# A change to a kernel

A Trainium2 kernel in raw Bass. Each change is traced through the code before it is run; then its result is given, and at the end why.

## The inputs

From the reference program:

~~~python
D_MODEL = 1024
BATCH = 1
SEQ = 256
DEPTH = 2
CHUNK = 64
N_MIXERS = 2
N_A = (DEPTH + 1) // 2
N_B = DEPTH // 2
NORM_EPS = 1e-6
MLA_HEADS = 8
QK_NOPE = 128
QK_ROPE = 64
QK_HEAD = QK_NOPE + QK_ROPE
V_HEAD = 128
Q_LORA = 384
KV_LORA = 256
ROPE_BASE = 10000.0
Q_BLOCK = 128
LRU_WIDTH = D_MODEL
LRU_HEADS = 8
LRU_BLOCK = LRU_WIDTH // LRU_HEADS
CONV_WIDTH = 4
LRU_C = 8.0
DENSE_FF = 2816
N_EXPERTS = 8
TOP_K = 2
EXPERT_FF = 3584
MAX_POS_OFFSET = 8192
kernel_name = "hybrid_mla_rglru_moe_stream_encoder"
~~~

The reference program's inputs, by name, type and shape:

~~~text
x: float32 [1, 256, 1024]
positions: int32 [1, 256]
norm_mix: float32 [2, 1024]
norm_ffn: float32 [2, 1024]
mla_w_in: float32 [1, 1024, 704]
mla_g_qa: float32 [1, 384]
mla_w_qb: float32 [1, 384, 1536]
mla_g_kva: float32 [1, 256]
mla_w_kvb: float32 [1, 256, 2048]
mla_g_qn: float32 [1, 192]
mla_g_kn: float32 [1, 192]
mla_w_o: float32 [1, 1024, 1024]
lru_w_in: float32 [1, 1024, 2048]
lru_b_in: float32 [1, 2048]
lru_conv_w: float32 [1, 4, 1024]
lru_conv_b: float32 [1, 1024]
lru_w_gate_a: float32 [1, 8, 128, 128]
lru_b_gate_a: float32 [1, 8, 128]
lru_w_gate_i: float32 [1, 8, 128, 128]
lru_b_gate_i: float32 [1, 8, 128]
lru_lambda: float32 [1, 1024]
lru_w_out: float32 [1, 1024, 1024]
lru_b_out: float32 [1, 1024]
ffn_w1: float32 [1, 1024, 2816]
ffn_w3: float32 [1, 1024, 2816]
ffn_w2: float32 [1, 2816, 1024]
moe_w_router: float32 [1, 1024, 8]
moe_b_router: float32 [1, 8]
moe_w1: float32 [1, 8, 1024, 3584]
moe_w3: float32 [1, 8, 1024, 3584]
moe_w2: float32 [1, 8, 3584, 1024]
~~~

## The kernel

This version passes the check below. Parts that the changes do not touch are left out, as marked.

~~~python
from contextlib import ExitStack
import numpy as np
import concourse.bass as bass
from concourse import mybir
ALU = mybir.AluOpType
ACT = mybir.ActivationFunctionType
AX = mybir.AxisListType
F32 = mybir.dt.float32
F32R = mybir.dt.float32r
I32 = mybir.dt.int32
U32 = mybir.dt.uint32
P = 128
BANK = 512
# ... lines 14 to 30 left out
class Region:
    def __init__(self, nc, base, size):
        self.nc, self.base, self.at, self.end = nc, base, base, base + size
    def take(self, name, shape, dtype=F32):
        size = 4 * int(np.prod(shape[1:]))
        tensor = self.nc.alloc_sbuf_tensor_at(name, shape, dtype, offset=self.at)
        self.at += (size + 31) // 32 * 32
        assert self.at <= self.end, (name, self.at, self.end)
        return tensor
    def skip(self, size):
        part = Region(self.nc, self.at, size)
        self.at += size
        assert self.at <= self.end
        return part
class Chain:
    def __init__(self, engine, sem):
        self.engine, self.sem, self.count = engine, sem, 0
# ... lines 48 to 55 left out
def encoder_trunk(nc, x, positions, norm_mix, norm_ffn, mla_w_in, mla_g_qa, mla_w_qb, mla_g_kva,
# ... lines 57 to 60 left out
    _, SEQ, D = x.shape
    TT = SEQ // P
    KD = D // P
# ... lines 64 to 86 left out
    U_Q = [add((0, rows_of(w_qb, 0, KQ, slice(i * BANK, (i + 1) * BANK)))) for i in range(3)]
# ... lines 88 to 91 left out
    U_F1, U_F3, U_F2 = {}, {}, {}
    for s in range(FSTEPS + 1):
        cols = slice(s * 256, (s + 1) * 256)
        if s < FSTEPS:
            U_F1[s] = add((0, rows_of(ffn_w1[0], 0, KD, cols)))
# ... lines 97 to 108 left out
    CHUNK = 2 * BANK
    MCOLS = [(c, min(CHUNK, EFF - c)) for c in range(0, EFF, CHUNK)]
    MSTEPS = len(MCOLS)
    assert EFF % BANK == 0 and MCOLS[-1][1] == BANK and D == CHUNK and E % GROUP == 0
# ... lines 113 to 120 left out
            for name, table in (("w1", M_W1), ("w3", M_W3)):
                for j in range(KD // n):
                    table[t, j] = len(body_units)
                    body_units.append((name, j * n, n, c0, w))
        if t:
            c0, w = MCOLS[t - 1]
            for j in range(w // (2 * P)):
                M_W2[t - 1, j] = len(body_units)
                body_units.append(("w2", c0 // P + 2 * j, 2, 0, D))
    N_BODY = len(body_units)
    UPS = [KD // (UNIT // w) for c0, w in MCOLS]
    DOWNS = [w // (2 * P) for c0, w in MCOLS]
    TURN_AT = [M_W1[t + 1, 1 if UPS[t + 1] > 2 else 0] for t in range(MSTEPS - 1)] + [M_W2[MSTEPS - 2, 1]]
    assert N_BODY % RAW_SLOTS == 0 and N_BODY % MOE_AHEAD == 0 and AHEAD < HI_SLOTS
    OCC = N_BODY // RAW_SLOTS
    order = ([N_ATT % ATT_SLOTS] + list(range(ATT_SLOTS, RAW_SLOTS))
             + [(N_ATT + i) % ATT_SLOTS for i in range(1, ATT_SLOTS)])
    FAR_SLOTS = RAW_SLOTS - ATT_SLOTS
    KEPT = LSTEPS - 1
    def slot_of(g):
        if g < N_ATT:
            return g % ATT_SLOTS
        return order[(g - N_ATT if g < N_PRE else g - N_ATT + KEPT) % RAW_SLOTS]
    landed_at, count = [], [0] * RAW_SLOTS
    for g, parts in enumerate(units):
        count[slot_of(g)] += 16 * len(parts)
        landed_at.append(count[slot_of(g)])
    for g in range(N_PRE, N_PRE + MOE_AHEAD):
        landed_at.append(count[slot_of(g)] + 16)
        width.append(UNIT)
# ... lines 151 to 158 stand in the diff
    w_hi = [Region(nc, hi_region.base + (i - N_PRE) % HI_SLOTS * UNIT * 4, UNIT * 4).take(f"w_hi{i}", [P, UNIT], F32R)
            for i in range(HI_SLOTS)]
    raw = [Region(nc, raw_region.base + i * UNIT * 4, UNIT * 4).take(f"w_raw{i}", [P, UNIT])
           for i in range(RAW_SLOTS)]
    w_lo = [Region(nc, raw_region.base + i * UNIT * 4, UNIT * 4).take(f"w_lo{i}", [P, UNIT], F32R)
            for i in range(RAW_SLOTS)]
    ident = sbuf.take("ident", [P, P])
    rows = sbuf.take("vector_rows", [P, P])
    lam = [sbuf.take(f"lam{i}", [P, LRU_HEADS]) for i in range(6)]
    cols = sbuf.take("vector_cols", [P, P])
    ones = sbuf.take("ones", [P, P])
    before = sbuf.take("before", [P, P])
    slot_ids = sbuf.take("slot_ids", [P, 2 * P])
    expert_ids = sbuf.take("expert_ids", [P, E])
    w_router = sbuf.take("w_router", [P, KD, E])
    b_router = sbuf.take("b_router", [P, E])
    sumsq = sbuf.take("sumsq", [P, 8])
    rstd = sbuf.take("rstd", [P, 8])
    minus_half = sbuf.take("minus_half", [P, 16])
    rank = sbuf.take("rank", [P, TT, E])
    gates = sbuf.take("gates", [P, TT, E])
    keys, keys_down, key_at = sbuf.take("keys", [P, E]), sbuf.take("keys_down", [P, E]), sbuf.take("key_at", [P, E], U32)
    top_keys = sbuf.take("top_keys", [P, E], I32)
    top_experts = sbuf.take("top_experts", [P, E], I32)
    slot_gate = sbuf.take("slot_gate", [P, 1])
    decay = sbuf.take("decay", [P, 2, LRU_HEADS])
    def over(base, size):
        return Region(nc, base, size)
    m = over(mid.base, 18432)
    trig = [m.take(f"trig{i}", [P, TT, HALF]) for i in range(4)]
    m = over(mid.base + 8192, 18432 - 8192)
    xn = m.take("x_normed", [P, TT, D])
    m = over(mid.base, 18432)
    kr = m.take("k_rope", [P, TT, HEADS, ROPE])
    qr = m.take("q_rope", [P, TT, HEADS, ROPE])
    rope_t = [m.take(f"rope_t{i}", [P, TT, HEADS, HALF]) for i in range(4)]
    junk = over(mid.base + 8192, 8192).take("squares", [P, UNIT])
    m = over(mid.base, 18432)
# ... lines 197 to 202 stand in the diff
    lc_lo = m.take("lru_lo", [P, 2, SEQ], F32R)
    homes = [m.at] + [raw_region.base + slot_of(N_PRE - RAW_SLOTS + s) * UNIT * 4 for s in range(KEPT)]
    xc, ra, iu, tm, ly_hi, ly_lo = [], [], [], [], [], []
    for s, home in enumerate(homes):
        m = over(home, UNIT * 4)
        for bufs, name in ((xc, "xb_conv"), (ra, "r_then_a"), (iu, "i_then_y"), (tm, "t_then_mult")):
            bufs.append(m.take(f"{name}{s}", [P, 2, SEQ]))
        ly_hi.append(over(home + 2048, 2048).take(f"lru_y_hi{s}", [P, 2, SEQ], F32R))
        ly_lo.append(over(home + 6144, 2048).take(f"lru_y_lo{s}", [P, 2, SEQ], F32R))
    a_squared = gate = xc
    m = over(mid.base, 18432)
    rx = m.take("router_x", [P, TT, D])
    rxT = m.take("router_xT", [P, KD, SEQ])
    rsm = [m.take(f"router_small{i}", [P, TT, 8]) for i in range(10)]
    ridx = m.take("router_idx", [P, TT, 8], U32)
    m = over(mid.base, 18432)
    selT = m.take("select_T", [P, SEQ], F32R)
    e_h = m.take("expert_h", [P, CHUNK])
    hT_hi = m.take("expert_hT_hi", [P, CHUNK], F32R)
    hT_lo = m.take("expert_hT_lo", [P, CHUNK], F32R)
    m = over(hi_region.base + MOE_AHEAD * UNIT * 4, (HI_SLOTS - MOE_AHEAD) * UNIT * 4)
    in_hi = m.take("expert_in_hi", [P, KD, GROUP * P], F32R)
    in_lo = m.take("expert_in_lo", [P, KD, GROUP * P], F32R)
    sel = m.take("select", [P, TT, GROUP * P], F32R)
    y_hi = [m.take("expert_out_hi0", [P, BANK], F32R)]
    y_lo = [m.take("expert_out_lo0", [P, BANK], F32R)]
    m = over(mid.base + 18432 - 4096, 4096)
    y_hi.append(m.take("expert_out_hi1", [P, BANK], F32R))
    y_lo.append(m.take("expert_out_lo1", [P, BANK], F32R))
    far = over(raw_region.base + ATT_SLOTS * UNIT * 4, (RAW_SLOTS - ATT_SLOTS) * UNIT * 4)
    hcat_at = far.at
    hcat = far.take("hcat", [P, TT, CAT])
    lat_at = far.at
# ... lines 236 to 240 left out
    qT_at = far.at
    qT = far.take("qT_nope", [P, HEADS, SEQ])
    act_junk = over(qT_at, 8192).take("act_squares", [P, UNIT])
# ... lines 244 to 254 left out
    krT = over(hcat_at, 5632).take("kT_rope", [P, HEADS // 2, SEQ])
    q_junk = over(lat_at, 6144).take("q_squares", [P, HEADS * QK_HEAD])
    soft = over(lat_at, 10240)
# ... lines 258 to 278 left out
    with ctx:
        ps = ctx.enter_context(nc.psum_tensor("ps", [P, 8, BANK], F32))
        def sem(name):
            return ctx.enter_context(nc.semaphore(name))
        raw_landed = [sem(f"raw_landed{i}") for i in range(RAW_SLOTS)]
        hi_ready = sem("hi_ready")
        lo_ready = sem("lo_ready")
        unit_used = sem("unit_used")
        trig_ready = sem("trig_ready")
        mix_landed = sem("mix_landed")
        x_landed, vec_landed, small_landed, pos_landed = (
            sem("x_landed"), sem("vec_landed"), sem("small_landed"), sem("pos_landed"))
        const_ready = sem("const_ready")
        rows_turned = sem("rows_turned")
        cols_ready = sem("cols_ready")
        sq_act, sq_dve = sem("sq_act"), sem("sq_dve")
        rstd_ready = sem("rstd_ready")
        xn0_ready, xn_ready = sem("xn0_ready"), sem("xn_ready")
        xn_turned = sem("xn_turned")
        act_hi_ready, act_lo_ready = sem("act_hi_ready"), sem("act_lo_ready")
        sum_ready = sem("sum_ready")
        res_ready = sem("res_ready")
        cat_ready = sem("cat_ready")
        cat_sq = sem("cat_sq")
        lat_rstd, lat_turned = sem("lat_rstd"), sem("lat_turned")
        lat_hi_ready, lat_lo_ready = sem("lat_hi_ready"), sem("lat_lo_ready")
        kv0_copied, kv1_copied, q_copied = sem("kv0_copied"), sem("kv1_copied"), sem("q_copied")
        kn0_scaled = sem("kn0_scaled")
        head_sq, head_sq_act, head_rstd = sem("head_sq"), sem("head_sq_act"), sem("head_rstd")
        kq_normed, kq_turned = sem("kq_normed"), sem("kq_turned")
        kqT_act, kqT_dve = sem("kqT_act"), sem("kqT_dve")
        scores_ready, smax_ready, exp_ready = sem("scores_ready"), sem("smax_ready"), sem("exp_ready")
        probs_ready, probs_turned, probsT_ready = (
            sem("probs_ready"), sem("probs_turned"), sem("probsT_ready"))
# ... lines 313 to 318 stand in the diff
        gate_ready, sig_ready, at_ready, v_ready, mult_ready = (
            sem("gate_ready"), sem("sig_ready"), sem("at_ready"), sem("v_ready"), sem("mult_ready"))
        y_ready, y_hi_ready, y_lo_ready = sem("y_ready"), sem("y_hi_ready"), sem("y_lo_ready")
        lam_exp, lam_ready = sem("lam_exp"), sem("lam_ready")
        w_gained = sem("w_gained")
        gain_rows, rx_ready, rx_turned, rxT_ready = (
            sem("gain_rows"), sem("rx_ready"), sem("rx_turned"), sem("rxT_ready"))
        tok_hi_ready, tok_lo_ready = sem("tok_hi_ready"), sem("tok_lo_ready")
        logits_ready, top_ready, top_exp, mask_ready, ranks_ready, routed = (
            sem("logits_ready"), sem("top_ready"), sem("top_exp"), sem("mask_ready"),
            sem("ranks_ready"), sem("routed"))
        sel_ready, gathered, selT_turned = sem("sel_ready"), sem("gathered"), sem("selT_turned")
        in_hi_ready, in_lo_ready = sem("in_hi_ready"), sem("in_lo_ready")
        y_lo_split, y_zeroed = sem("y_lo_split"), sem("y_zeroed")
        selT_ready, gate_col_ready = sem("selT_ready"), sem("gate_col_ready")
        silu_ready, h_ready = sem("silu_ready"), sem("h_ready")
        h_turned, hT_hi_ready, hT_lo_ready = sem("h_turned"), sem("hT_hi_ready"), sem("hT_lo_ready")
        out_hi_ready = sem("out_hi_ready")
        scattered = sem("scattered")
        keys_sorted = sem("keys_sorted")
        dve_own, pool_own, out_sem = sem("dve_own"), sem("pool_own"), sem("out_sem")
        R_PRE = 3 * 2 * TT
        block = ctx.enter_context(nc.Block())
        def experts(engine, body, prologue=None, last=None, extra=None):
            if prologue:
                prologue()
            for p in range(E // GROUP - 1 if last else E // GROUP):
                body(p * GROUP, p * GROUP, 0)
            if last:
                last(E - GROUP, E - GROUP, 0)
            engine.wait_ge(keys_sorted, 1)
# ... lines 350 to 360 left out
        TURNS = sum(w // BANK for _, w in MCOLS)
        IN_BANKS = KD * GROUP * P // BANK
# ... lines 363 to 375 left out
        def _(sp):
# ... lines 377 to 379 left out
            for g, parts in enumerate(units):
                if g <= N_ATT:
                    if g >= ATT_SLOTS:
                        sp.wait_ge(unit_used, g - ATT_SLOTS + 1)
                elif g <= N_ATT + FAR_SLOTS:
                    sp.wait_ge(pv_ready, HEADS)
                else:
                    sp.wait_ge(unit_used, g - RAW_SLOTS + 1)
                for c0, src in parts:
                    n, w = src.shape[1], src.shape[2]
                    dst = raw[slot_of(g)][:, c0:c0 + n * w].rearrange("p (k n) -> p k n", k=n)
                    sp.dma_start(dst, src).then_inc(raw_landed[slot_of(g)], 16)
            def one_pass(base, d, e):
                one = slice(e, e + 1) if isinstance(e, int) else bass.ds(e, 1)
                w1, w3, w2 = (w[0, one] for w in (moe_w1, moe_w3, moe_w2))
                for u, (name, k0, n, c0, w) in enumerate(body_units):
                    src = {"w1": w1, "w3": w3, "w2": w2}[name][:, k0 * P:(k0 + n) * P, c0:c0 + w]
                    slot = slot_of(N_PRE + u)
                    dst = raw[slot][:, :].rearrange("p (k n) -> p k n", k=n)
                    if isinstance(base, int) and base + d * N_BODY + u < RAW_SLOTS:
                        sp.wait_ge(unit_used, min(N_PRE + u - RAW_SLOTS + KEPT + 1, N_PRE))
                    else:
                        sp.wait_ge(unit_used, base + (d * N_BODY + N_PRE + u - RAW_SLOTS + 1))
                    sp.dma_start(dst, src.rearrange("o (k p) n -> p (o k) n", p=P)).then_inc(raw_landed[slot], 16)
            def body(n, e, off):
                base = held(sp, n * N_BODY)
                for d in range(GROUP):
                    one_pass(base, d, e + d)
# ... lines 408 to 410 left out
            for i in range(TT):
                for b in range(2):
                    at = slice(b * BANK, (b + 1) * BANK)
                    sp.wait_ge(res_ready, sp.snap(done * 4 + (R_PRE + 2 * i + b + 1)))
                    sp.dma_start(out[0, i * P:(i + 1) * P, at], res[:, i, at]).then_inc(out_sem, 16)
            sp.wait_ge(out_sem, 16 * 2 * TT)
        @block.gpsimd
        def _(pool):
            own = Chain(pool, pool_own)
            def power(dst, src, n, scale, bias, done):
                own.link(pool.tensor_scalar(dst, src, scale, bias, ALU.mult, ALU.add))
                pool.tensor_tensor(dst, dst, minus_half[:, 0:n], ALU.pow).then_inc(done, 1)
# ... lines 423 to 428 left out
            pool.affine_select(out=ident[:], in_=ident[:], compare_op=ALU.not_equal, fill=1.0,
                               base=0, pattern=[[-1, P]], channel_multiplier=1).then_inc(const_ready, 1)
# ... lines 431 to 446 left out
            own.step(pool.affine_select(out=before[:], in_=before[:], compare_op=ALU.is_gt, fill=0.0,
                                        base=0, pattern=[[1, P]], channel_multiplier=-1))
            own.step(pool.memset(mask[0:P // 2, P // 2:P], NEG))
            own.step(pool.iota(slot_ids[:], pattern=[[1, 2 * P]], base=0, channel_multiplier=0,
                               allow_small_or_imprecise_dtypes=True))
            own.step(pool.iota(expert_ids[:], pattern=[[1, E]], base=0, channel_multiplier=0,
# ... lines 453 to 478 left out
        def _(pe):
            def product(dst, a, b, start, stop):
                pe.matmul(dst, a[0], b[0], start=start, stop=False)
                pe.matmul(dst, a[0], b[1], start=False, stop=False)
                return pe.matmul(dst, a[1], b[0], start=False, stop=stop)
            def parts(pair, *index):
                return tuple(t[index] for t in pair)
            acts = (act_hi, act_lo)
            def token_block(k, i):
                return tuple(t[:, k * SEQ + i * P:k * SEQ + (i + 1) * P] for t in acts)
            def tokens(k):
                return tuple(t[:, k * SEQ:(k + 1) * SEQ] for t in acts)
            def cols_of(g, c0, n):
                return tuple(t[:, c0:c0 + n] for t in split_ap(g))
# ... lines 493 to 512 left out
            for j, g in enumerate(U_WIN):
                use(g)
                for kk in range(2):
                    k = 2 * j + kk
                    pe.wait_ge(act_lo_ready, k + 1)
                    for i in range(TT):
                        for c in range(2):
                            w = CAT // 2
                            ins = product(ps[:, 2 * i + c, 0:w], token_block(k, i),
                                          cols_of(g, kk * CAT + c * w, w), k == 0, k == KD - 1)
                ins.then_inc(unit_used, 1)
# ... lines 524 to 534 left out
            for j, g in enumerate(U_KV):
# ... lines 536 to 538 left out
                for i in range(TT):
                    for c in range(2):
                        for k in range(KKV):
                            ins = product(ps[:, 4 * j + 2 * i + c, :],
                                          parts(lat, slice(None), KQ + k, slice(i * P, (i + 1) * P)),
                                          cols_of(g, k * 1024 + c * BANK, BANK), k == 0, k == KKV - 1)
                ins.then_inc(unit_used, 1)
            for j, g in enumerate(U_Q):
                use(g)
                for i in range(TT):
                    pe.wait_ge(kv1_copied if j == 1 else kv0_copied, 2 * i + (6 if j == 2 else 2))
                    for k in range(KQ):
                        ins = product(ps[:, 2 * j + i, :],
                                      parts(lat, slice(None), k, slice(i * P, (i + 1) * P)),
                                      cols_of(g, k * BANK, BANK), k == 0, k == KQ - 1)
                ins.then_inc(unit_used, 1)
# ... lines 555 to 557 left out
            for b in range(12):
                bank = (6 + b) % 8
# ... lines 560 to 566 left out
                for kk in range(2):
                    for i in range(TT):
# ... lines 569 to 578 left out
                        ins = pe.transpose(ps[:, bank, kk * SEQ + i * P:kk * SEQ + (i + 1) * P], src, ident[:])
# ... lines 580 to 582 left out
            def scores(h):
                if h >= 4:
                    pe.wait_ge(exp_ready, 2 * (h - 3))
                for i in range(TT):
                    dst = ps[:, h % 4, i * P:i * P + (i + 1) * P]
                    pe.matmul(dst, qT[:, h, i * P:(i + 1) * P], kT[:, h, 0:(i + 1) * P],
                              start=True, stop=False)
                    pe.matmul(dst, qrT[:, h, i * P:(i + 1) * P], krT[:, h // 2, 0:(i + 1) * P],
# ... lines 591 to 607 left out
                          start=True, stop=False)
                pe.matmul(ps[:, 6 + h % 2, P:SEQ], vt[:, 1, h, :], prT[h % 2][:, SEQ:3 * P],
                          start=False, stop=True).then_inc(pv_ready, 1)
            for h in range(HEADS + 3):
                if h < HEADS:
                    scores(h)
                if 2 <= h < HEADS + 2:
                    turn_probs(h - 2)
                if h >= 3:
                    values(h - 3)
            def into_residual(g, chunk_parts, first, last):
                use(g)
                if last:
                    for i in range(TT):
                        for c in range(2):
                            for kk in range(2):
                                ins = product(ps[:, 2 * i + c, :], chunk_parts(kk, i),
                                              cols_of(g, kk * D + c * BANK, BANK), first and kk == 0, kk == 1)
                            ins.then_inc(unit_used if (i, c) == (TT - 1, 1) else sum_ready, 1)
                    return
                for kk in range(2):
                    for i in range(TT):
                        a = chunk_parts(kk, i)
                        for c in range(2):
                            ins = product(ps[:, 2 * i + c, :], a, cols_of(g, kk * D + c * BANK, BANK),
                                          first and kk == 0, False)
                ins.then_inc(unit_used, 1)
            for j, g in enumerate(U_WO):
                pe.wait_ge(o_lo_ready, 2 * j + 2)
                into_residual(g, lambda kk, i: token_block(2 * j + kk, i), j == 0, j == 3)
            turn_norm(1)
# ... lines 639 to 649 stand in the diff
                if s == 0:
                    pe.wait_ge(res_ready, 4)
                into_residual(U_F2[s], lambda kk, i: (f_hi[:, kk * SEQ + i * P:kk * SEQ + (i + 1) * P],
                                                      f_lo[:, kk * SEQ + i * P:kk * SEQ + (i + 1) * P]),
                              s == 0, s == FSTEPS - 1)
            for s in range(FSTEPS + 1):
# ... lines 656 to 667 stand in the diff
                use(g)
                for c in range(2):
                    for k in range(KD):
                        if g == U_X[0] and c == 0:
                            pe.wait_ge(act_lo_ready, 2 * KD + k + 1)
                        ins = product(ps[:, bank, c * SEQ:(c + 1) * SEQ],
                                      cols_of(g, k * 256 + c * P, P), tokens(k), k == 0, k == KD - 1)
                if counted:
                    ins.then_inc(unit_used, 1)
            def lru_out(s):
                pe.wait_ge(y_lo_ready, s + 1)
                into_residual(U_O[s], lambda kk, i: (ly_hi[s][:, kk, i * P:(i + 1) * P], ly_lo[s][:, kk, i * P:(i + 1) * P]),
                              False, s == LSTEPS - 1)
            def lru_gates(s, done, count):
                if s == 0:
                    use(U_GA)
                pe.wait_ge(sig_ready, 4 * s)
                pe.wait_ge(xc_lo_ready, s + 1)
                for a in range(2):
                    for c in range(2):
                        ins = product(ps[:, 6 + a, c * SEQ:(c + 1) * SEQ],
                                      cols_of(U_GA, (a * LRU_HEADS + 2 * s + c) * P, P),
                                      (lc_hi[:, c, :], lc_lo[:, c, :]), True, True)
                ins.then_inc(done, count)
            def bias_rows():
                pe.wait_ge(res_ready, 8)
                for i in range(TT):
                    for k in range(KD):
                        bias = ident[:, R_BO + k:R_BO + k + 1].to_broadcast([P, P])
                        pe.matmul(ps[:, 2 * i + k // 4, k % 4 * P:(k % 4 + 1) * P], bias, rows[:],
                                  start=k % 4 == 0, stop=False)
# ... lines 699 to 717 left out
            lru_gates(3, unit_used, 2)
# ... lines 719 to 751 left out
            def gather(base, s_base):
                pe.wait_ge(sel_ready, s_base + GROUP * TT)
                per = BANK // (GROUP * P)
                for k in range(KD):
                    for j, src in enumerate((act_hi, act_lo)):
# ... lines 757 to 762 left out
            def scatter(base, number):
                pe.wait_ge(selT_ready, number)
                for i in range(TT):
                    for b in range(2):
                        pe.wait_ge(y_lo_split, base + (b + 1))
# ... lines 768 to 771 left out
            def one_pass(bases, d, e, kind):
# ... lines 773 to 793 left out
                def up(table, t, first_bank):
                    c0, w = MCOLS[t]
                    for j in range(UPS[t]):
# ... lines 797 to 801 left out
                        for k in range(nk):
                            kk = k0 + k
                            a = (in_hi[:, kk, col:col + P], in_lo[:, kk, col:col + P])
                            for b in range(w // BANK):
                                ins = product(ps[:, first_bank + b, :], a, cols_of(N_PRE + u, k * w + b * BANK, BANK),
                                              kk == 0, kk == KD - 1)
                        ins.then_inc(unit_used, 1)
# ... lines 809 to 815 left out
                def down(t):
                    for j in range(DOWNS[t]):
# ... lines 818 to 820 left out
                        for k in range(2):
                            c = 2 * j + k
                            for b in range(2):
                                ins = product(ps[:, 4 + b, :], (hT_hi[:, c * P:(c + 1) * P], hT_lo[:, c * P:(c + 1) * P]),
                                              cols_of(N_PRE + u, k * D + b * BANK, BANK),
                                              t == 0 and c == 0, t == MSTEPS - 1 and c == 3)
                        ins.then_inc(unit_used, 1)
                        if u == TURN_AT[MSTEPS - 1]:
                            turn(MSTEPS - 1)
                            if kind == "next":
                                gather(g_base + KD * GROUP * P // BANK, gs_base + GROUP * TT)
# ... lines 832 to 851 left out
            def group(n, e, off, kind):
                bases = pass_bases(pe, n, False)
                for d in range(GROUP):
                    one_pass(bases, d, e + d, "mid" if d < GROUP - 1 else kind)
# ... lines 856 to 859 left out
        def _(act):
            split = [0]
            def hi(g):
# ... lines 863 to 865 left out
                if g >= HI_SLOTS:
                    act.wait_ge(unit_used, g - HI_SLOTS + 1)
# ... lines 868 to 878 left out
            def norm_hi(i, gain):
                for k in range(KD):
                    act.wait_ge(xn_turned, 4 * i + k // 2 + 1)
                    act.activation(act_hi[:, k * SEQ:(k + 1) * SEQ], ps[:, 4 + k // 2, k % 2 * SEQ:(k % 2 + 1) * SEQ],
# ... lines 883 to 888 left out
            act.wait_ge(unit_used, U_WIN[-1] + 1)
# ... lines 890 to 911 left out
            def copy_kv(j):
                act.wait_ge(unit_used, U_KV[j] + 1)
# ... lines 914 to 920 left out
            def head_squares(which, src, width, squares):
                for h in range(HEADS):
                    act.activation(squares[:, h * width:(h + 1) * width], src[:, 0, h, :], ACT.Square,
                                   accum_out=ssh[:, which, h:h + 1]).then_inc(head_sq_act, 1)
# ... lines 925 to 931 left out
            for j in range(3):
                hi(9 + j)
                act.wait_ge(unit_used, U_Q[j] + 1)
                for i in range(TT):
                    q_flat = qn[:, i, :, :].rearrange("p h d -> p (h d)")
                    act.activation(q_flat[:, j * BANK:(j + 1) * BANK], ps[:, 2 * j + i, :], ACT.Copy,
# ... lines 938 to 944 left out
            for b in range(0, 12, 2):
                bank = (6 + b) % 8
                act.wait_ge(kq_turned, b + 1)
                src = ps[:, bank, :].rearrange("p (a t) -> p a t", a=2)
# ... lines 949 to 959 left out
                    act.activation(qrT[ROPE:P, h + 1:h + 4:2, :], src[ROPE:P], ACT.Copy).then_inc(kqT_act, 1)
            def exps(h):
                act.wait_ge(smax_ready, h + 1)
                if h >= 4:
                    act.wait_ge(probs_turned, h - 3)
                for i in range(TT):
                    at = slice(i * P, i * P + (i + 1) * P)
                    act.activation(pr[h % 4][:, at], ps[:, h % 4, at], ACT.Exp, bias=smax[:, h, i:i + 1],
                                   scale=rsh[:, 1, i * HEADS + h:i * HEADS + h + 1],
                                   accum_out=ssum[:, h, i:i + 1]).then_inc(exp_ready, 1)
            def probs_T(h):
                act.wait_ge(probs_turned, h + 1)
                if h >= 2:
                    act.wait_ge(pv_ready, h - 1)
                act.activation(prT[h % 2][:], ps[:, 4 + h % 2, 0:3 * P], ACT.Copy).then_inc(probsT_ready, 1)
            def head_hi(h):
                act.wait_ge(pv_ready, h + 1)
                act.activation(act_hi[:, h * SEQ:(h + 1) * SEQ], ps[:, 6 + h % 2, 0:SEQ],
                               ACT.Copy).then_inc(o_hi_ready, 1)
            for h in range(HEADS + 3):
                if h < HEADS:
                    exps(h)
                if 2 <= h < HEADS + 2:
                    probs_T(h - 2)
                if h >= 3:
                    head_hi(h - 3)
            for g in range(12, 17):
                hi(g)
            norm_squares(1)
            norm_apply(1)
# ... lines 990 to 998 stand in the diff
            hi(N_ATT + AHEAD)
            f_gate(0)
            hi(N_ATT + AHEAD + 1)
            f_split(0)
            act.wait_ge(lam_ready, 1)
            act.activation(lam[1][:], lam[0][:], ACT.Exp).then_inc(lam_exp, 1)
            for s in range(1, FSTEPS):
                hi(U_F1[s] + AHEAD)
                f_gate(s)
                hi(U_F1[s] + AHEAD + 1)
                f_split(s)
                hi(U_F1[s] + AHEAD + 2)
            norm_squares(2)
            norm_apply(2)
            norm_hi(2, R_MIX + KD)
            def x_work(s):
                act.wait_ge(unit_used, U_X[s] + 1)
                if s:
                    act.wait_ge(conv_ready, 2 * s)
                for c in range(2):
                    b = R_BIN + KD + 2 * s + c
                    act.activation(xpad[:, c, 3:3 + SEQ], ps[:, 4 + s % 2, c * SEQ:(c + 1) * SEQ], ACT.Identity,
                                   bias=cols[:, b:b + 1]).then_inc(xb_ready, 1)
            def conv_hi(s):
                act.wait_ge(conv_ready, 2 * (s + 1))
                act.activation(lc_hi[:], xc[s][:], ACT.Copy).then_inc(xc_hi_ready, 1)
            def sigmoids(s):
                if s < LSTEPS - 1:
                    act.wait_ge(gates_done, s + 1)
                else:
                    act.wait_ge(unit_used, U_G[0] + 1)
                for a, dst in enumerate((ra[s], iu[s])):
                    for c in range(2):
                        b = (R_BA, R_BI)[a] + 2 * s + c
                        act.activation(dst[:, c, :], ps[:, 6 + a, c * SEQ:(c + 1) * SEQ], ACT.Sigmoid,
# ... lines 1034 to 1045 left out
            def gelu(s):
                act.wait_ge(unit_used, U_G[s] + 1)
# ... lines 1048 to 1096 left out
            for i in range(TT):
                act.wait_ge(rx_ready, 2 * (i + 1))
                act.activation(act_hi[:, i * D:(i + 1) * D], rx[:, i, :], ACT.Copy).then_inc(tok_hi_ready, 1)
# ... lines 1100 to 1102 left out
            def take_in(base):
                per = BANK // (GROUP * P)
                for b in range(IN_BANKS):
                    act.wait_ge(gathered, base + (b + 1))
                    act.activation(in_hi[:, per * b:per * (b + 1), :], ps[:, b, :].rearrange("p (k t) -> p k t", k=per),
                                   ACT.Copy).then_inc(in_hi_ready, 1)
            def one_pass(bases, d, l_base, kind):
                u_base, t_base, v_base, h_base, s_base, n, g_base, gs_base = bases
                u0, t0, v0, h0 = d * N_BODY + N_PRE, d * MSTEPS, d * TURNS, d * 2
                def hi_of(u):
# ... lines 1113 to 1115 left out
                    act.wait_ge(unit_used, u_base + (u0 + u - MOE_AHEAD + 1))
                    act.activation(w_hi[hi_slot(N_PRE + u)][:], raw[slot][:], ACT.Copy).then_inc(hi_ready, 1)
                def silu(t):
                    w = MCOLS[t][1]
                    act.wait_ge(unit_used, u_base + (u0 + M_W1[t, UPS[t] - 1] + 1))
                    act.activation(e_h[:, 0:w], ps[:, 0:w // BANK, :].rearrange("p b n -> p (b n)"),
                                   ACT.Silu).then_inc(silu_ready, 1)
                def turned(t):
                    for b in range(MCOLS[t][1] // BANK):
                        act.wait_ge(h_turned, v_base + (v0 + 2 * t + b + 1))
                        act.activation(hT_hi[:, b * BANK:(b + 1) * BANK], ps[:, 6 + b, :], ACT.Copy).then_inc(hT_hi_ready, 1)
# ... lines 1127 to 1146 left out
                if kind in ("mid", "next"):
                    for u in range(MOE_AHEAD - 1):
                        hi_of(N_BODY + u)
                act.wait_ge(unit_used, u_base + (u0 + N_BODY))
# ... lines 1151 to 1154 left out
                if kind in ("mid", "next"):
# ... lines 1156 to 1159 left out
            def group(n, e, off, kind):
                bases, l_base = pass_bases(act, n, False), held(act, n * (16 * OCC))
                for d in range(GROUP):
                    one_pass(bases, d, l_base, "mid" if d < GROUP - 1 else kind)
# ... lines 1164 to 1167 left out
        def _(dve):
# ... lines 1169 to 1187 left out
            def norm_lo(i, gain):
                for k in range(KD):
                    dve.wait_ge(act_hi_ready, KD * i + k // 2 * 2 + 2)
                    at = slice(k * SEQ, (k + 1) * SEQ)
                    dve.scalar_tensor_tensor(out=act_lo[:, at], in0=ps[:, 4 + k // 2, k % 2 * SEQ:(k % 2 + 1) * SEQ],
                                             scalar=cols[:, gain + k:gain + k + 1], in1=act_hi[:, at].bitcast(F32),
# ... lines 1194 to 1236 left out
            def rope(x1, x2, o1, o2, shape, done=None):
                t = [r[:][tuple(slice(0, n) for n in shape)] for r in rope_t]
                c = cos[:].unsqueeze(2).to_broadcast(shape)
                s = sin[:].unsqueeze(2).to_broadcast(shape)
                for dst, a, b in ((t[0], x1, c), (t[1], x2, s), (t[2], x1, s), (t[3], x2, c)):
                    own.step(dve.tensor_tensor(dst, a, b, ALU.mult))
# ... lines 1243 to 1253 left out
            def copy_kv(j):
                dve.wait_ge(unit_used, U_KV[j] + 1)
# ... lines 1256 to 1290 left out
            for b in range(1, 12, 2):
                bank = (6 + b) % 8
# ... lines 1293 to 1299 left out
                src = ps[:, bank, :].rearrange("p (a t) -> p a t", a=2)
# ... lines 1301 to 1312 left out
            def score_max(h):
                dve.wait_ge(scores_ready, h + 1)
                for i in range(TT):
                    own.step(dve.tensor_reduce(smax[:, h, i:i + 1], ps[:, h % 4, i * P:i * P + (i + 1) * P], AX.X, ALU.max))
# ... lines 1317 to 1319 left out
            def normalise(h):
                dve.wait_ge(exp_ready, 2 * h + 2)
                own.link(dve.reciprocal(sinv[:, h, :], ssum[:, h, :]))
                for i in range(TT):
                    at = slice(i * P, i * P + (i + 1) * P)
                    dve.tensor_scalar(pr[h % 4][:, at], pr[h % 4][:, at], sinv[:, h, i:i + 1], None,
                                      ALU.mult).then_inc(probs_ready, 1)
            def head_lo(h):
                dve.wait_ge(o_hi_ready, h + 1)
                at = slice(h * SEQ, (h + 1) * SEQ)
                dve.tensor_tensor(act_lo[:, at], ps[:, 6 + h % 2, 0:SEQ], act_hi[:, at].bitcast(F32),
                                  ALU.subtract).then_inc(o_lo_ready, 1)
            dve.wait_ge(head_rstd, 2)
            for h in range(HEADS + 3):
                if h < HEADS:
                    score_max(h)
                if 1 <= h <= HEADS:
                    normalise(h - 1)
                if h >= 3:
                    head_lo(h - 3)
            def add_residual(last_unit, n):
                for i in range(TT):
                    for c in range(2):
                        if (i, c) == (TT - 1, 1):
                            dve.wait_ge(unit_used, last_unit + 1)
                        else:
                            dve.wait_ge(sum_ready, 3 * n + 2 * i + c + 1)
                        at = slice(c * BANK, (c + 1) * BANK)
                        dve.tensor_tensor(res[:, i, at], res[:, i, at], ps[:, 2 * i + c, :], ALU.add).then_inc(res_ready, 1)
            for g in range(12, 17):
                lo(g)
            add_residual(U_WO[-1], 0)
            norm_scale(1)
# ... lines 1353 to 1367 stand in the diff
            for k in range(KD):
                r = R_FFN + KD + k
                dve.tensor_scalar(w_router[:, k, :], w_router[:, k, :], cols[:, r:r + 1], None,
                                  ALU.mult).then_inc(w_gained, 1)
            absl, z, d, w, w2, acc = lam
            lam_cols = cols[:, R_LAM:R_LAM + LRU_HEADS]
            own.link(dve.tensor_scalar(d[:], lam_cols, -1.0, None, ALU.mult))
            dve.tensor_tensor(absl[:], lam_cols, d[:], ALU.min).then_inc(lam_ready, 1)
            dve.wait_ge(lam_exp, 1)
            own.link(dve.tensor_scalar(d[:], z[:], 2.0, None, ALU.add))
            own.link(dve.reciprocal(d[:], d[:]))
            own.link(dve.tensor_tensor(w[:], z[:], d[:], ALU.mult))
            own.link(dve.tensor_tensor(w2[:], w[:], w[:], ALU.mult))
            own.link(dve.memset(acc[:], 2.0 / 19))
            for k in range(17, 0, -2):
                own.link(dve.tensor_tensor(acc[:], acc[:], w2[:], ALU.mult))
                own.link(dve.tensor_scalar(acc[:], acc[:], 2.0 / k, None, ALU.add))
            own.link(dve.tensor_tensor(acc[:], acc[:], w[:], ALU.mult))
            own.link(dve.tensor_scalar(d[:], cols[:, R_LAM:R_LAM + LRU_HEADS], 0.0, None, ALU.min))
            own.link(dve.tensor_tensor(d[:], d[:], acc[:], ALU.subtract))
            own.step(dve.tensor_scalar(decay[:, 0, :], d[:], -8.0, None, ALU.mult))
# ... lines 1389 to 1394 stand in the diff
                    lo(U_F1[s] + AHEAD + 2)
            add_residual(U_F2[FSTEPS - 1], 1)
            norm_scale(2)
            norm_apply(2)
            norm_lo(2, R_MIX + KD)
            lo(U_F1[FSTEPS - 1] + AHEAD + 2)
            own.link(dve.memset(xpad[:, :, 0:3], 0.0))
            def conv(s):
                dve.wait_ge(xb_ready, 2 * (s + 1))
                for c in range(2):
                    h = 2 * s + c
                    def tap(j):
                        return cols[:, R_CW + j * KD + h:R_CW + j * KD + h + 1]
                    own.step(dve.tensor_scalar(xc[s][:, c, :], xpad[:, c, 0:SEQ], tap(0), cols[:, R_CB + h:R_CB + h + 1],
                                               ALU.mult, ALU.add))
                own.settle()
                for j in range(1, 4):
                    for c in range(2):
                        h = 2 * s + c
                        w_j = cols[:, R_CW + j * KD + h:R_CW + j * KD + h + 1]
                        ins = dve.scalar_tensor_tensor(out=xc[s][:, c, :], in0=xpad[:, c, j:j + SEQ], scalar=w_j,
                                                       in1=xc[s][:, c, :], op0=ALU.mult, op1=ALU.add)
                        ins.then_inc(conv_ready, 1) if j == 3 else own.step(ins)
                    own.settle()
            def conv_lo(s):
                dve.wait_ge(xc_hi_ready, s + 1)
                dve.tensor_tensor(lc_lo[:], xc[s][:], lc_hi[:].bitcast(F32), ALU.subtract).then_inc(xc_lo_ready, 1)
            def gated(s):
                dve.wait_ge(sig_ready, 4 * (s + 1))
                own.step(dve.tensor_tensor(iu[s][:], iu[s][:], xc[s][:], ALU.mult))
            def scale_of(s):
# ... lines 1426 to 1483 left out
            for i in range(TT):
                for c in range(2):
                    at = slice(c * BANK, (c + 1) * BANK)
                    dve.scalar_tensor_tensor(out=rx[:, i, at], in0=res[:, i, at], scalar=rstd[:, i:i + 1],
                                             in1=ps[:, 4 + c, :], op0=ALU.mult, op1=ALU.mult).then_inc(rx_ready, 1)
            for i in range(TT):
                dve.wait_ge(tok_hi_ready, i + 1)
                at = slice(i * D, (i + 1) * D)
                dve.tensor_tensor(act_lo[:, at], rx[:, i, :], act_hi[:, at].bitcast(F32),
# ... lines 1493 to 1531 left out
            def take_in(base):
                per = BANK // (GROUP * P)
                for b in range(IN_BANKS):
                    dve.wait_ge(in_hi_ready, base + (b + 1))
                    at = slice(per * b, per * (b + 1))
                    dve.tensor_tensor(in_lo[:, at, :], ps[:, b, :].rearrange("p (k t) -> p k t", k=per),
                                      in_hi[:, at, :].bitcast(F32), ALU.subtract).then_inc(in_lo_ready, 1)
            def add_scattered(base):
                for i in range(TT):
                    for b in range(2):
                        dve.wait_ge(scattered, base + (2 * i + b + 1))
                        at = slice(b * BANK, (b + 1) * BANK)
                        dve.tensor_tensor(res[:, i, at], res[:, i, at], ps[:, 2 + 2 * i + b, :],
                                          ALU.add).then_inc(res_ready, 1)
            def one_pass(bases, d, e, off, kind):
# ... lines 1547 to 1553 left out
                def mult(t):
                    w = MCOLS[t][1]
                    dve.wait_ge(unit_used, u_base + (u0 + M_W3[t, UPS[t] - 1] + 1))
                    dve.wait_ge(silu_ready, t_base + (t0 + t + 1))
                    dve.tensor_tensor(e_h[:, 0:w], e_h[:, 0:w], ps[:, 2:2 + w // BANK, :].rearrange("p b n -> p (b n)"),
                                      ALU.mult).then_inc(h_ready, 1)
                def turned(t):
                    for b in range(MCOLS[t][1] // BANK):
                        dve.wait_ge(hT_hi_ready, v_base + (v0 + 2 * t + b + 1))
                        at = slice(b * BANK, (b + 1) * BANK)
                        dve.tensor_tensor(hT_lo[:, at], ps[:, 6 + b, :], hT_hi[:, at].bitcast(F32),
# ... lines 1565 to 1590 left out
                if kind in ("mid", "next"):
# ... lines 1592 to 1598 left out
                if kind in ("mid", "next"):
# ... lines 1600 to 1615 left out
            def group(n, e, off, kind):
                bases = pass_bases(dve, n, False)
                for d in range(GROUP):
                    one_pass(bases, d, e + d, off, "mid" if d < GROUP - 1 else kind)
# ... lines 1620 to 1642 left out
~~~

## The check

Each version is built for the chip and then run in the instruction-level simulator with its race detector on. The run must end, and the outputs must be finite and agree with the reference within bounds. A version can fail by a data race, a semaphore race, a deadlock, NaN or inf, wrong values, a read of memory that it has not written, or a refusal by the build. The simulator fills memory that was never written with NaN and refuses most reads of bytes that still belong to an earlier tile.

## Change 1, to the kernel above

~~~diff
--- before.py
+++ after.py
@@ -151,8 +151,8 @@
     slot_count = list(count)
     sbuf = Region(nc, SBUF_BASE, SBUF_END - SBUF_BASE)
     res = sbuf.take("residual", [P, TT, D])
-    act_hi = sbuf.take("act_hi", [P, KD * SEQ], F32R)
-    act_lo = sbuf.take("act_lo", [P, KD * SEQ], F32R)
+    act_both = sbuf.take("act_both", [P, 2, KD * SEQ], F32R)
+    act_hi, act_lo = act_both[:, 0, :], act_both[:, 1, :]
     mid = sbuf.skip(18432)
     raw_region = sbuf.skip(RAW_SLOTS * UNIT * 4)
     hi_region = sbuf.skip(HI_SLOTS * UNIT * 4)
@@ -197,6 +197,7 @@
     f_h = [m.take(f"ffn_h{i}", [P, BANK]) for i in range(2)]
     f_hi = m.take("ffn_h_hi", [P, BANK], F32R)
     f_lo = m.take("ffn_h_lo", [P, BANK], F32R)
+    f_b = over(mid.base + 16384, 2048).take("ffn_up", [P, BANK])
     m = over(mid.base, 18432)
     xpad = m.take("xb_padded", [P, 2, SEQ + 4])
     lc_hi = m.take("lru_hi", [P, 2, SEQ], F32R)
@@ -313,6 +314,7 @@
         pv_ready, o_hi_ready, o_lo_ready = sem("pv_ready"), sem("o_hi_ready"), sem("o_lo_ready")
         f_silu, f_h_ready, f_hi_ready, f_lo_ready = (
             sem("f_silu"), sem("f_h_ready"), sem("f_hi_ready"), sem("f_lo_ready"))
+        f_a_summed, f_b_summed = sem("f_a_summed"), sem("f_b_summed")
         gates_done = sem("gates_done")
         xb_ready, conv_ready, xc_hi_ready, xc_lo_ready = (
             sem("xb_ready"), sem("conv_ready"), sem("xc_hi_ready"), sem("xc_lo_ready"))
@@ -639,11 +641,19 @@
             def ffn_up(g, s, which):
                 use(g)
                 for c in range(2):
+                    bank = 4 + 2 * which + c
                     for k in range(KD):
                         if s == 0 and which == 0 and c == 0:
                             pe.wait_ge(act_lo_ready, KD + k + 1)
-                        ins = product(ps[:, 4 + 2 * (s % 2) + which, c * SEQ:(c + 1) * SEQ],
-                                      cols_of(g, k * 256 + c * P, P), tokens(k), k == 0, k == KD - 1)
+                        w = cols_of(g, k * 256 + c * P, P)
+                        def whole():
+                            return pe.matmul(ps[:, bank, :].rearrange("p (j t) -> p j t", j=2), w[0],
+                                             act_both[:, :, k * SEQ:(k + 1) * SEQ], start=k == 0, stop=k == KD - 1)
+                        if k == 0:
+                            whole()
+                        pe.matmul(ps[:, bank, 0:SEQ], w[1], act_hi[:, k * SEQ:(k + 1) * SEQ], start=False, stop=False)
+                        if k:
+                            ins = whole()
                 ins.then_inc(unit_used, 1)
             def ffn_down(s):
                 pe.wait_ge(f_lo_ready, s + 1)
@@ -656,12 +666,14 @@
                 if s < FSTEPS:
                     if s == 0:
                         pe.wait_ge(act_lo_ready, KD + 2)
-                    if s >= 2:
-                        pe.wait_ge(f_h_ready, s - 1)
+                    else:
+                        pe.wait_ge(f_a_summed, s)
                     ffn_up(U_F1[s], s, 0)
                 if s:
                     ffn_down(s - 1)
                 if s < FSTEPS:
+                    if s:
+                        pe.wait_ge(f_b_summed, s)
                     ffn_up(U_F3[s], s, 1)
             turn_norm(2)
             def lru_in(g, bank, counted=True):
@@ -990,9 +1002,8 @@
             hi(17)
             norm_hi(1, R_FFN)
             def f_gate(s):
-                b = 4 + 2 * (s % 2)
-                act.wait_ge(unit_used, U_F1[s] + 1)
-                act.activation(f_h[s % 2][:], ps[:, b, :], ACT.Silu).then_inc(f_silu, 1)
+                act.wait_ge(f_a_summed, s + 1)
+                act.activation(f_h[s % 2][:], f_h[s % 2][:], ACT.Silu).then_inc(f_silu, 1)
             def f_split(s):
                 act.wait_ge(f_h_ready, s + 1)
                 act.activation(f_hi[:], f_h[s % 2][:], ACT.Copy).then_inc(f_hi_ready, 1)
@@ -1353,15 +1364,23 @@
             norm_apply(1)
             norm_lo(1, R_FFN)
             lo(17)
+            def fold(dst, bank):
+                both = ps[:, bank:bank + 2, :].rearrange("p c (j t) -> p c t j", j=2)
+                return dve.tensor_reduce(dst[:].rearrange("p (c t) -> p c t", c=2), both, AX.X, ALU.add)
+            def sum_a(s):
+                dve.wait_ge(unit_used, U_F1[s] + 1)
+                fold(f_h[s % 2], 4).then_inc(f_a_summed, 1)
             def f_mult(s):
-                b = 4 + 2 * (s % 2)
                 h = f_h[s % 2][:]
                 dve.wait_ge(unit_used, U_F3[s] + 1)
+                fold(f_b, 6).then_inc(f_b_summed, 1)
+                dve.wait_ge(f_b_summed, s + 1)
                 dve.wait_ge(f_silu, s + 1)
-                dve.tensor_tensor(h, h, ps[:, b + 1, :], ALU.mult).then_inc(f_h_ready, 1)
+                dve.tensor_tensor(h, h, f_b[:], ALU.mult).then_inc(f_h_ready, 1)
                 dve.wait_ge(f_hi_ready, s + 1)
                 dve.tensor_tensor(f_lo[:], f_h[s % 2][:], f_hi[:].bitcast(F32), ALU.subtract).then_inc(f_lo_ready, 1)
             lo(N_ATT + AHEAD)
+            sum_a(0)
             f_mult(0)
             lo(N_ATT + AHEAD + 1)
             dve.wait_ge(small_landed, 32)
@@ -1389,6 +1408,7 @@
             own.link(dve.tensor_scalar(decay[:, 1, :], d[:], 8.0, None, ALU.mult))
             for s in range(1, FSTEPS):
                 lo(U_F1[s] + AHEAD)
+                sum_a(s)
                 lo(U_F1[s] + AHEAD + 1)
                 f_mult(s)
                 if s < FSTEPS - 1:
~~~

### Trace

1. Hunks in order.
 - `act_hi`, `act_lo` become the two halves of one tensor `act_both`, [P, 2, 2048] F32R.
 - New `f_b` of 2048 bytes at `mid.base + 16384`.
 - New semaphores `f_a_summed`, `f_b_summed`.
 - `ffn_up`: banks 4+2·which+c, a 512-wide matmul over both halves plus a 256-wide one.
 - PE loop: the wait on `f_h_ready` goes; waits on `f_a_summed` and `f_b_summed` come.
 - `f_gate`: reads and writes `f_h` in place instead of reading PSUM.
 - DVE: `fold`, `sum_a`, a changed `f_mult`, and calls of `sum_a`.

2. `act_both`. `take` gives 4·2·2048 = 16384 bytes, equal to 8192 + 8192, so every later offset stays. `act_hi = act_both[:, 0, :]` is now an access pattern, not a tensor. Its printed uses are all slices such as `act_hi[:, at].bitcast(F32)`. Slicing an access pattern already occurs in `r[:][tuple(...)]` and `src[ROPE:P]`, and an integer index drops its dim in `ps[:, bank, :]`. The dtype stays F32R, and each partition's row is two runs of 2048 elements.

3. `f_b` bytes. `f_h` (2·2048), `f_hi`, `f_lo` fill mid 0..8192. `xn` and `junk` start at 8192 and take 8192 bytes, ending at 16384. `kr` 4096, `qr` 4096 and four `rope_t` of 2048 end at 16384. So 16384..18432 overlaps none of those. Later, `rsm` and `y_hi[1]`/`y_lo[1]` reach it, but they belong to the router and expert phases. The last reader of `f_b` is the multiply of the last step, whose `f_h_ready` leads through `f_hi_ready`, `f_lo_ready`, the last `ffn_down` and `add_residual`. That order precedes those writers.

4. Arithmetic of `ffn_up`. For k = 0: `whole()` with start=True writes w_hi·act_hi into columns 0..255 and w_hi·act_lo into 256..511; then w_lo·act_hi adds to 0..255. For k = 1..7: the w_lo matmul adds first, then `whole()`, with stop=True at k = 7. The sum of the halves is the same three products as before. Is the accumulation intact in the bank? The Trainium skill's PSUM page says a first_mm clears the bits of the whole 2 KiB bank and later matmuls add where set. Only one start occurs per bank per use, and it covers all 512 columns, so the narrow matmul finds its bits set. Each c now has its own bank, so c = 1 cannot clear c = 0.

5. Operand shapes. The moving operand `act_both[:, :, k*SEQ:(k+1)*SEQ]` is [128, 2, 256] with steps 2048 and 1; the output is `ps[:, bank, :]` as [128, 2, 256]. That is 512 fp32 columns, one bank exactly. `whole` captures `w`, `k`, `bank`, but is called within the same trip. `ins` is bound from k = 1 on and is the last matmul, so `unit_used` rises after everything.

6. First trip against the norm transposes. `norm_lo(1)` reads bank 4 + k//2. PE waits `act_lo_ready` KD+2 = 10, so both readers are done with bank 4 (k = 0, 1; `norm_lo` itself waits for both hi copies of that bank). Bank 4 is then written for c = 0, with waits rising to 16. Does c = 1, now in bank 5, meet k = 2, 3 still being read? The wait to 16 has passed by the end of c = 0, and that covers banks 5 to 7. F3[0] writes 6 and 7 after it.
 `whole` at k reads lo block k, and the wait KD+k+1 precedes it; hi came earlier.

7. Reuse of banks 4, 5. s = 1: `pe.wait_ge(f_a_summed, 1)`, met only by `sum_a(0)`'s reduce on completion. A middle s = 5 waits 5, set by `sum_a(4)`. The removed wait `f_h_ready >= s - 1` guarded double buffering by s%2, which no longer exists. Its ACT reader of PSUM is gone too.
 Banks 6, 7: F3[s] waits `f_b_summed >= s`, set by the fold of step s-1. While DVE folds 4, 5, PE writes 0–3 and then 6, 7; while it folds 6, 7 PE may write 4, 5. No bank is shared.
 After the last step, `ffn_down(FSTEPS - 1)` waits `f_lo_ready` FSTEPS, behind both folds, before `turn_norm(2)`.

8. `fold`. Input: `"p c (j t) -> p c t j"` on [128, 2, 512] gives [128, 2, 256, 2] with steps 512, 1, 256; three free dims. Axis X reduces j; the output [128, 2, 256] is the contiguous 512 of `f_h` or `f_b`. The argument order matches `dve.tensor_reduce(smax..., ps..., AX.X, ALU.max)`. There is one PSUM input, an SBUF output, and fp32 throughout, so low precision does not arise. Column order c·256 + t is what `f_hi[:, kk * SEQ + ...]` expects.

9. `f_h` hazards. RAW: ACT waits `f_a_summed >= s + 1`; DVE's multiply waits `f_silu >= s + 1`. Could `sum_a(2)` overwrite `f_h[0]` while step 0 still reads it? ACT's `f_split(0)` raised `f_hi_ready` 1, waited on by DVE; DVE's subtraction raised `f_lo_ready` 1, waited on by PE in `ffn_down(0)` during s = 1. F1[2] comes after it on PE, and `sum_a(2)` waits for F1[2]'s `unit_used`. The chain orders it without relying on DVE queue order.
 The first fold into mid 0..2048 follows F1[0], long after the rope buffers were turned.

10. `f_b` hazards. RAW on one engine: the Trainium skill's VectorE page warns that DRAIN does not make it safe. `dve.wait_ge(f_b_summed, s + 1)` stands between fold and multiply. WAR: the multiply raises `f_h_ready`, ACT's `f_split` follows, and DVE waits `f_hi_ready` before proceeding to the next fold.

11. Deadlock question: does `f_gate(s)` now depend on something DVE does late? DVE before `sum_a(s)` runs `lo(U_F1[s] + AHEAD)`, whose hi counterpart ACT issues before `f_gate(s)`. For s = 1 the `lam_exp` wait is served by ACT after `f_split(0)`, before its s = 1 trip. PE's F1[s] needs `sum_a(s-1)`, which needs only F1[s-1]. F3[s] needs the fold of s-1, already behind `f_lo_ready >= s`. `f_split(s)` follows `f_gate(s)` as DVE needs. At the first trip `f_mult(0)` waits F3[0], which PE issues without any wait on ACT's silu. No cycle appears; the bodies of `hi`, `lo` and `use` are partly left out.

12. Semaphores: each new one has a single incrementing engine, DVE, with its increments separated by the waits above, and it is never cleared.

13. Weighing. No fault was found. The riskiest access is DVE's fold of banks 4, 5 against the next F1, closed by `pe.wait_ge(f_a_summed, s)`; next is the in-place `f_h`, closed through `f_lo_ready`. Residual doubt is the builder's handling of the 4-D reduce and of left-out uses of `act_hi` as a tensor. The forecast is that the version passes.

Verdict before the run: it passes the check (chance of passing: 86 in 100).

### Result

The version passed the check. It also gave the right result on a Trainium2 chip.

## Why change 1 passed

A near version was refused by the build:

~~~text
AssertionError: tensor_tensor: in0 and in1 cannot both be in PSUM; an instruction reads at most one non-scalar input from PSUM (copy one to SBUF first)
  line 1659, in kernel: encoder_trunk(nc, *args)
  line 1175, in encoder_trunk: @block.vector
  line 1381, in _: sum_a(0)
  line 1369, in sum_a: dve.tensor_tensor(f_h[s % 2][:].rearrange("p (c t) -> p c t", c=2), a, b, ALU.add).then_inc(f_a_summed, 1)
~~~

From that version to this one (the hunks that bear on the fault; 2 others are left out):

~~~diff
--- before.py
+++ after.py
@@ -1362,15 +1365,14 @@
             norm_lo(1, R_FFN)
             lo(17)
-            def halves(bank):
-                return tuple(ps[:, bank:bank + 2, j * SEQ:(j + 1) * SEQ] for j in range(2))
+            def fold(dst, bank):
+                both = ps[:, bank:bank + 2, :].rearrange("p c (j t) -> p c t j", j=2)
+                return dve.tensor_reduce(dst[:].rearrange("p (c t) -> p c t", c=2), both, AX.X, ALU.add)
             def sum_a(s):
                 dve.wait_ge(unit_used, U_F1[s] + 1)
-                a, b = halves(4)
-                dve.tensor_tensor(f_h[s % 2][:].rearrange("p (c t) -> p c t", c=2), a, b, ALU.add).then_inc(f_a_summed, 1)
+                fold(f_h[s % 2], 4).then_inc(f_a_summed, 1)
             def f_mult(s):
                 h = f_h[s % 2][:]
                 dve.wait_ge(unit_used, U_F3[s] + 1)
-                a, b = halves(6)
-                dve.tensor_tensor(f_b[:].rearrange("p (c t) -> p c t", c=2), a, b, ALU.add).then_inc(f_b_summed, 1)
+                fold(f_b, 6).then_inc(f_b_summed, 1)
                 dve.wait_ge(f_b_summed, s + 1)
                 dve.wait_ge(f_silu, s + 1)
~~~

The weak point is adding the two halves that the 512-wide matmul leaves side by side in one bank: w_hi·act_hi in columns 0..255 and w_hi·act_lo in 256..511. Both halves lie in PSUM, so adding them as two operands means two PSUM inputs.

The near version did that. `halves` returned two slices of `ps`, and `dve.tensor_tensor(..., a, b, ALU.add)` took both. The build refused it at `sum_a(0)` with "in0 and in1 cannot both be in PSUM". The same form stood in `f_mult`, which was not reached.

Here `fold` passes one operand, `both = ps[:, bank:bank + 2, :].rearrange("p c (j t) -> p c t j", j=2)`, and reduces the innermost j of 2. That is one PSUM input and an SBUF output in the order c·256 + t. The later multiply reads `f_b` and `h`, both in SBUF.

The deciding rule comes from the message. The Trainium skill's PSUM page agrees: a second PSUM tensor input to VectorE reads as zeros on trn2, with no error. On a chip the near version is not run.

Sequencing holds too: `pe.wait_ge(f_a_summed, s)` keeps F1[s] out of banks 4 and 5 until the fold has read them, and `f_b_summed` does so for banks 6 and 7.

The trace in hindsight. Step 8 decided it: "There is one PSUM input, an SBUF output".

Step 2 is false in "Its printed uses are all slices": `acts = (act_hi, act_lo)` and `enumerate((act_hi, act_lo))` use the whole names, and the second one's use of `src` is left out.

Step 3 is false in "`y_hi[1]`/`y_lo[1]` reach it": `y_hi[1]` spans mid 14336..16384 and stops where `f_b` starts; only `y_lo[1]`, 16384..18432, overlaps.

Step 11 is false in "needs only F1[s-1]": on DVE, `sum_a(s-1)` also stands behind `f_mult(s-2)` and `lo` calls. No cycle follows.

Step 11 rested on left-out bodies of `hi`, `lo` and `use`. The pass settles the doubts about the 4-D reduce and about `act_hi` as an access pattern.

To carry over. When a change makes VectorE add two parts of a PSUM result, count its PSUM tensor inputs: two slices of PSUM are refused, while one rearranged view reduced along its innermost axis is a single input.
